# A change to a kernel

A Trainium2 kernel in Tile. Each change is traced through the code before it is run; then its result is given, and at the end why.

## The reference

~~~python
import jax, jax.numpy as jnp
from jax import lax
import numpy as np
D_MODEL = 1024
BATCH = 1
SEQ = 1024
DEPTH = 1
CHUNK = 64
Q_BLOCK = 128
SB_HEADS = 8
SB_HEAD_DIM = 64
SB_WIDTH = SB_HEADS * SB_HEAD_DIM
HG_HEADS = 4
HG_HEAD_DIM = 128
HG_WIDTH = HG_HEADS * HG_HEAD_DIM
N_BRANCH = 2
D_FF = 4 * D_MODEL
IN_COLS = 3 * SB_WIDTH + 4 * HG_WIDTH + N_BRANCH * D_MODEL
EPS = 1e-6
kernel_name = "hybrid_stickbreak_hgrn2_gated_merge"
def rmsnorm(x, g):
    xf = x.astype(jnp.float32)
    y = xf * lax.rsqrt(jnp.mean(xf * xf, axis=-1, keepdims=True) + EPS)
    return y * g.astype(jnp.float32)
def split_heads(t, n_heads):
    b, s, w = t.shape
    return t.reshape(b, s, n_heads, w // n_heads).transpose(0, 2, 1, 3)
def merge_heads(t):
    b, h, s, d = t.shape
    return t.transpose(0, 2, 1, 3).reshape(b, s, h * d)
def stick_breaking_attention(q, k, v):
    b, h, s, dh = q.shape
    nb = s // Q_BLOCK
    scale = dh ** -0.5
    qb = q.reshape(b, h, nb, Q_BLOCK, dh).transpose(2, 0, 1, 3, 4)
    kpos = jnp.arange(s)
    def block(args):
        qi, i = args
        qpos = i * Q_BLOCK + jnp.arange(Q_BLOCK)
        z = jnp.einsum('bhqd,bhkd->bhqk', qi, k) * scale
        mask = kpos[None, :] < qpos[:, None]
        log_beta = jax.nn.log_sigmoid(z)
        log_rem = jnp.where(mask, log_beta - z, 0.0)
        between = lax.cumsum(log_rem, axis=3, reverse=True) - log_rem
        w = jnp.where(mask, jnp.exp(log_beta + between), 0.0)
        return jnp.einsum('bhqk,bhkd->bhqd', w, v)
    out = lax.map(block, (qb, jnp.arange(nb)))
    return out.transpose(1, 2, 0, 3, 4).reshape(b, h, s, dh)
def hgrn2_chunkwise(q, k, v, log_f):
    b, h, s, dk = q.shape
    dv = v.shape[-1]
    nc = s // CHUNK
    def to_chunks(t):
        return t.reshape(b, h, nc, CHUNK, t.shape[-1]).transpose(2, 0, 1, 3, 4)
    qc, kc, vc, gc = to_chunks(q), to_chunks(k), to_chunks(v), to_chunks(log_f)
    causal = jnp.arange(CHUNK)[:, None] >= jnp.arange(CHUNK)[None, :]
    def step(state, inp):
        qi, ki, vi, gi = inp
        bcum = jnp.cumsum(gi, axis=2)
        diff = bcum[:, :, :, None, :] - bcum[:, :, None, :, :]
        decay = jnp.exp(jnp.where(causal[:, :, None], diff, -jnp.inf))
        scores = jnp.einsum('bhtd,bhsd,bhtsd->bhts', qi, ki, decay)
        o = jnp.einsum('bhts,bhse->bhte', scores, vi) \
            + jnp.einsum('bhtd,bhde->bhte', qi * jnp.exp(bcum), state)
        b_last = bcum[:, :, -1:, :]
        k_dec = ki * jnp.exp(b_last - bcum)
        state = jnp.exp(b_last[:, :, 0, :])[..., None] * state \
            + jnp.einsum('bhsd,bhse->bhde', k_dec, vi)
        return state, o
    s0 = jnp.zeros((b, h, dk, dv), jnp.float32)
    _, o = lax.scan(step, s0, (qc, kc, vc, gc))
    return o.transpose(1, 2, 0, 3, 4).reshape(b, h, s, dv)
def hybrid_layer(x, layer, norm1_g, w_in, b_gate, lb_logits, hg_norm_g, w_o_sb, w_o_hg, w_out,
                 norm2_g, w_ff1, w_ff2):
    f32 = jnp.float32
    xn = rmsnorm(x, norm1_g[layer])
    u = xn @ w_in[layer].astype(f32)
    c = np.cumsum([SB_WIDTH, SB_WIDTH, SB_WIDTH, HG_WIDTH, HG_WIDTH, HG_WIDTH, HG_WIDTH, D_MODEL])
    q_sb, k_sb, v_sb, f_raw, i_hg, q_hg, g_hg, gate_sb, gate_hg = jnp.split(u, list(c), axis=-1)
    o_sb = stick_breaking_attention(split_heads(q_sb, SB_HEADS), split_heads(k_sb, SB_HEADS),
                                    split_heads(v_sb, SB_HEADS))
    o_sb = merge_heads(o_sb)
    lb_all = jnp.cumsum(jax.nn.softmax(lb_logits.astype(f32), axis=0), axis=0)
    lb = lb_all[layer]
    sig = jax.nn.sigmoid(f_raw)
    f = lb + (1.0 - lb) * sig
    log_f = jnp.log(f)
    k_hg = (1.0 - lb) * jax.nn.sigmoid(-f_raw)
    o_hg = hgrn2_chunkwise(split_heads(jax.nn.silu(q_hg), HG_HEADS), split_heads(k_hg, HG_HEADS),
                           split_heads(i_hg, HG_HEADS), split_heads(log_f, HG_HEADS))
    o_hg = rmsnorm(o_hg, hg_norm_g[layer].reshape(HG_HEADS, 1, HG_HEAD_DIM))
    o_hg = merge_heads(o_hg) * jax.nn.silu(g_hg)
    bg = b_gate[layer].astype(f32)
    g_a = jax.nn.sigmoid(gate_sb + bg[:D_MODEL])
    g_b = jax.nn.sigmoid(gate_hg + bg[D_MODEL:])
    merged = g_a * (o_sb @ w_o_sb[layer].astype(f32)) + g_b * (o_hg @ w_o_hg[layer].astype(f32))
    h = x.astype(f32) + merged @ w_out[layer].astype(f32)
    hn = rmsnorm(h, norm2_g[layer])
    a = jnp.square(jax.nn.relu(hn @ w_ff1[layer].astype(f32)))
    h = h + a @ w_ff2[layer].astype(f32)
    return h
def setup_inputs(seed: int = 0) -> dict:
    key = jax.random.key(seed)
    ks = jax.random.split(key, 14)
    f32 = jnp.float32
    def nrm(k, shape, fan_in):
        return jax.random.normal(k, shape, f32) * (fan_in ** -0.5)
    return {
        "x": jax.random.normal(ks[0], (BATCH, SEQ, D_MODEL), f32),
        "norm1_g": 1.0 + 0.05 * jax.random.normal(ks[1], (DEPTH, D_MODEL), f32),
        "w_in": nrm(ks[2], (DEPTH, D_MODEL, IN_COLS), D_MODEL),
        "b_gate": 0.05 * jax.random.normal(ks[3], (DEPTH, N_BRANCH * D_MODEL), f32),
        "lb_logits": 0.5 * jax.random.normal(ks[4], (DEPTH + 1, HG_WIDTH), f32),
        "hg_norm_g": 1.0 + 0.05 * jax.random.normal(ks[5], (DEPTH, HG_WIDTH), f32),
        "w_o_sb": nrm(ks[6], (DEPTH, SB_WIDTH, D_MODEL), SB_WIDTH),
        "w_o_hg": nrm(ks[7], (DEPTH, HG_WIDTH, D_MODEL), HG_WIDTH),
        "w_out": nrm(ks[8], (DEPTH, D_MODEL, D_MODEL), D_MODEL),
        "norm2_g": 1.0 + 0.05 * jax.random.normal(ks[9], (DEPTH, D_MODEL), f32),
        "w_ff1": nrm(ks[10], (DEPTH, D_MODEL, D_FF), D_MODEL),
        "w_ff2": nrm(ks[11], (DEPTH, D_FF, D_MODEL), D_FF),
        "final_g": 1.0 + 0.05 * jax.random.normal(ks[12], (D_MODEL,), f32),
    }
def reference(x, norm1_g, w_in, b_gate, lb_logits, hg_norm_g, w_o_sb, w_o_hg, w_out,
              norm2_g, w_ff1, w_ff2, final_g):
    h = x.astype(jnp.float32)
    for layer in range(DEPTH):
        h = hybrid_layer(h, layer, norm1_g, w_in, b_gate, lb_logits, hg_norm_g, w_o_sb, w_o_hg,
                         w_out, norm2_g, w_ff1, w_ff2)
    return rmsnorm(h, final_g).astype(x.dtype)
_drawn_inputs = setup_inputs
def setup_inputs(seed=0):
    import zlib
    import numpy as np
    out = dict(_drawn_inputs(seed))
    spreads = {}
    factors = {'b_gate': 6.422, 'lb_logits': 2.921, 'hg_norm_g': 3.533}
    for name, (base, spread) in spreads.items():
        noise = np.random.default_rng([zlib.crc32(name.encode()), seed]).standard_normal(out[name].shape)
        drawn = base * np.exp(spread * noise) if base else spread * noise
        out[name] = __import__('jax').numpy.asarray(drawn.astype(out[name].dtype))
    for name, factor in factors.items():
        out[name] = (out[name] * factor).astype(out[name].dtype)
    return out
~~~

## The kernel

This version passes the check below. Parts that the changes do not touch are left out, as marked.

~~~python
from collections import deque
from contextlib import ExitStack
import concourse.bass as bass
import concourse.tile as tile
from concourse import mybir
from concourse._compat import with_exitstack
from concourse.masks import make_identity
F32 = mybir.dt.float32
F32R = mybir.dt.float32r
I32 = mybir.dt.int32
U8 = mybir.dt.uint8
AF = mybir.ActivationFunctionType
# ... lines 13 to 16 left out
P = 128
T = 1024
D = 1024
NT = T // P
KT = D // P
# ... lines 22 to 25 left out
NHG = 4
FF = 4096
NG = FF // 512
EPS = 1e-6
C_Q, C_K, C_V = 0, 512, 1024
C_F, C_I, C_QH, C_GH = 1536, 2048, 2560, 3072
C_GA, C_GB = 3584, 4608
# ... lines 33 to 50 left out
):
# ... lines 52 to 54 left out
    W_IN, W_OSB, W_OHG, W_OUT = w_in[0], w_o_sb[0], w_o_hg[0], w_out[0]
# ... lines 56 to 58 left out
    cpool = ctx.enter_context(tc.tile_pool(name="consts", bufs=1))
    small = ctx.enter_context(tc.tile_pool(name="small", bufs=2))
    spool = ctx.enter_context(tc.tile_pool(name="slots", bufs=N_FULL))
    hpool = ctx.enter_context(tc.tile_pool(name="halves", bufs=N_HALF))
    wpool = ctx.enter_context(tc.tile_pool(name="wts", bufs=2))
    psum = ctx.enter_context(tc.tile_pool(name="psum", bufs=8, space=PSUM))
    def slot(name, dt=F32):
        return spool.tile([P, 1024], dt, tag="s", name=name)
# ... lines 67 to 75 left out
    def dram(name, shape):
        return scratch.tile(shape, F32, tag=name, name=name)
# ... lines 78 to 108 left out
    def load(dst, src):
        last_load[0] = after(nc.sync.dma_start(dst, src), last_load[0])
# ... lines 111 to 128 left out
    def mul(out, a, b):
        return nc.vector.tensor_tensor(out=out, in0=a, in1=b, op=ALU.mult)
    def halves():
        return ((i, slice(i * 512, (i + 1) * 512)) for i in range(2))
# ... lines 133 to 136 left out
        for _ in range(n):
# ... lines 138 to 145 left out
    NPR = 44
    prm = cpool.tile([P, NPR], F32, tag="prm", name="prm")
# ... lines 148 to 162 left out
    def turn_vectors(i, j):
        c0, n = (sum(n for _, n in v) for v in (vectors[:i], vectors[i:j]))
# ... lines 165 to 169 left out
    G1, G2, BG, LB0, LB1, HGN = 0, 8, 16, 32, 36, 40
# ... lines 171 to 243 left out
    def norm_transpose(acts, half, b0, n, between=None):
# ... lines 245 to 253 left out
        ahead = 6 if between else 0
# ... lines 255 to 258 left out
        for kt in range(KT):
# ... lines 260 to 267 left out
            in_turn(
                "dve",
                nc.vector.scalar_tensor_tensor(
# ... lines 271 to 274 left out
                    op0=ALU.mult,
# ... lines 276 to 278 left out
    class Quads:
# ... lines 280 to 282 left out
        def part(t, pr, n):
            return t.rearrange("p (k t) -> p k t", k=2)[:, :, pr * P : (pr + n) * P]
        def fill(self, q, b0, src, name):
            for kp in range(KT // 2):
# ... lines 287 to 303 left out
                if q == 0:
                    self.split(1 + kp // 2, kp % 2, self.raw[q, kp], b0, 2)
        def split(self, i, kp, src, pr=0, n=4):
            if (i, kp) not in self.hl:
                self.hl[i, kp] = tuple(slot(f"sq{n_}{i}{kp}", F32R) for n_ in "hl")
            h, l = (self.part(t, pr, n) for t in self.hl[i, kp])
            self.last_lo = hi_lo(h, l, self.part(src, pr, n))
        def sums(self, pr, n, first=True, then=True):
            r = self.raw
            def tt(out, a, b, op):
                after(
                    nc.vector.tensor_tensor(
                        out=self.part(out, pr, n),
                        in0=self.part(a, pr, n),
                        in1=self.part(b, pr, n),
# ... lines 319 to 322 left out
            for kp in range(2):
                if pr == 0 and first:
                    self.s1.append(slot(f"sq1{kp}"))
                if first:
# ... lines 327 to 332 left out
        def sum_form(self, i):
# ... lines 334 to 341 left out
            for kp in range(2):
                self.split(i, kp, src[kp])
        def form(self, i, k, c0=0, n=512):
            h, l = self.hl[i, k // 2]
            c = (k % 2) * 512 + c0
# ... lines 347 to 352 stand in the diff
        def __init__(self, name, pieces, wide=False):
            self.name = name
# ... lines 355 to 358 left out
        def load(self, upto=None):
            self.raw = self.raw or []
            for i, dmas in list(enumerate(self.pieces))[len(self.raw) : upto]:
                if i in self.roomy:
                    r = slot(f"{self.name}r{i}")
                else:
                    r = wpool.tile([P, 1024], F32, tag="raw", name=f"{self.name}r{i}")
                for lo_c, n, src in dmas:
                    kt = src.shape[1]
                    dst = r.rearrange("p (k c) -> p k c", k=kt)
                    load(dst[:, :, lo_c : lo_c + n], src)
                self.raw.append(r)
        def split(self, upto=None):
            self.load(upto)
            self.hl = self.hl or []
            for i, r in list(enumerate(self.raw))[len(self.hl) : upto]:
                if self.wide:
                    h = slot(f"{self.name}h{i}", F32R)
                    l = slot(f"{self.name}l{i}", F32R)
                else:
                    h = wpool.tile([P, 1024], F32R, tag="whi", name=f"{self.name}h{i}")
                    l = wpool.tile([P, 1024], F32R, tag="wlo", name=f"{self.name}l{i}")
                lo = after(after(hi_lo(h, l, r), last_lo[0]), attended[0])
                if self.name == "wf1":
                    after(lo, silu[0])
                self.hl.append((h, l))
    def cols_unit(name, parts):
        dmas, c = [], 0
        for mat, c0, n in parts:
            dmas.append((c, n, mat[:, c0 : c0 + n].rearrange("(k p) c -> p k c", p=P)))
            c += n
        return Unit(name, [dmas])
    class Stream:
# ... lines 392 to 396 left out
        def add(self, units, body):
            self.jobs.append((units, body))
            return len(self.jobs)
        def _start(self):
            units, body = self.jobs[self.pos]
            for u in units:
                u.split()
# ... lines 404 to 406 left out
        def prefetch(self):
            nxt = []
            for us, _ in self.jobs[self.pos + 1 :]:
                nxt += [u for u in us if u.hl is None]
                if len(nxt) >= 2:
# ... lines 412 to 418 stand in the diff
            if self.gen is None:
                if self.pos >= len(self.jobs):
# ... lines 421 to 427 left out
        def advance(self, n, upto):
            for _ in range(n):
                if self.pos >= upto or not self.step():
                    return
        def finish(self, upto):
            while self.pos < upto:
                if not self.step():
                    return
    st = Stream()
    def three(ps, wh, wl, xh, xl, first, last, goes_on=False):
        matmul(ps, wh, xh, start=first, stop=False, skip_group_check=goes_on)
        matmul(ps, wh, xl, start=False, stop=False, skip_group_check=goes_on)
        matmul(ps, wl, xh, start=False, stop=last, skip_group_check=goes_on)
    def proj_half(ps, hl, mov, nk, half, wcol=lambda k: k * P, ts=slice(0, 512)):
# ... lines 442 to 448 left out
    def proj_jobs(group, acts):
        def body():
            for half in range(2):
                for name, unit, ep in group:
                    ps = bank(f"{name}_{half}")
                    yield from proj_half(ps, unit.hl[0], acts.mov, KT, half)
                    ep(ps, half)
        return st.add([u for _, u, _ in group], body)
    def token_steps(name, unit, acts, tbs, epilogue, lo_last=False, n=256):
        pk = 1024 // n
        for tb in tbs:
            ps = bank(f"{name}_{tb}")[:, 0:n]
            for lo in (False, True) if lo_last else (None,):
                for kt in range(KT):
# ... lines 463 to 465 left out
                    if lo is None:
                        three(ps, sh, sl, wh[:, cs], wl[:, cs], kt == 0, kt == KT - 1)
                        if kt < KT - 1 and kt % pk == pk - 1:
                            yield
                    elif lo:
                        matmul(ps, sh, wl[:, cs], start=False, stop=kt == KT - 1)
# ... lines 472 to 478 left out
    def wide_unit(name, mat, c0, n=256):
        rows = 1024 // n * P
        return Unit(
            name,
            [
                [(0, n, mat[r : r + rows, c0 : c0 + n].rearrange("(k p) c -> p k c", p=P))]
# ... lines 485 to 488 left out
    xn = Acts("xn")
    def first_norms(tbs):
# ... lines 491 to 504 left out
        for tb in tbs:
            first = tb == tbs[0]
# ... lines 507 to 529 left out
    def v_epilogue(quad):
        def ep(ps, tb):
# ... lines 532 to 540 left out
    def qk_epilogue(h):
        def ep(ps, half):
# ... lines 543 to 563 left out
    class FirstUnit(Unit):
        def load(self, upto=None):
            if self.raw is None:
                r = wpool.tile([P, 1024], F32, tag="raw", name=f"{self.name}r0")
                dst = r.rearrange("p (k c) -> p k c", k=KT)
                for ks in (slice(0, 4), slice(4, 8)):
                    for c, n, src in self.pieces[0]:
                        load(dst[:, ks, c : c + n], src[:, ks])
                self.raw = [r]
                self.hl = [
                    tuple(
                        wpool.tile([P, 1024], F32R, tag=n, name=f"{self.name}{n}")
                        for n in ("whi", "wlo")
                    )
                ]
        def split(self, part=None):
            if part is None:
                return
            cs = slice(part * 512, (part + 1) * 512)
            (h, l), r = self.hl[0], self.raw[0]
            hi_lo(h[:, cs], l[:, cs], r[:, cs])
    def first_job():
        name, u_qk, ep = qk_item(0)
# ... lines 587 to 603 left out
    j_qk = {0: j_first}
    for h in range(1, NHS):
        j_qk[h] = proj_jobs([qk_item(h)], xn)
# ... lines 607 to 612 left out
    def scores(h, qb):
# ... lines 614 to 618 left out
        for s0 in range(0, nk, step):
# ... lines 620 to 630 left out
            c0, e = int(s0 == 0), m - (s0 + m == nk)
# ... lines 632 to 640 left out
    def weights(h, qb):
# ... lines 642 to 645 left out
        for i, (a, b) in enumerate(parts):
            rr = rm[:, a:b][:, ::-1]
            sc = nc.vector.tensor_tensor_scan(
# ... lines 649 to 701 left out
    def values(h, qc):
# ... lines 703 to 727 left out
        to_come[h] = to_come.get(h, NT // 2) - 1
        if r and to_come[h] == 0:
            od[pair] = dram(f"od{pair}", [P, 1024])
            nc.gpsimd.dma_start(od[pair], osb.pop(pair))
    hg, ohg = {}, {}
    hg_sum, hg_level = [None], [None]
    def hg_slot(h, key, half):
        if half == 0:
            hg[h, key] = slot(f"{key}{h}")
        return hg[h, key][:, half * 512 : (half + 1) * 512]
    def f_epilogue(h):
        def ep(ps, half):
            pp, k = hg_slot(h, "pp", half), hg_slot(h, "k", half)
            nc.scalar.activation(k, ps, AF.Sigmoid, scale=-1.0)
            nc.scalar.activation(pp, ps, AF.Sigmoid)
            nc.vector.tensor_scalar(
                out=k, in0=k, scalar1=oml[:, h : h + 1], scalar2=None, op0=ALU.mult
            )
            nc.vector.tensor_scalar(
                out=pp,
                in0=pp,
                scalar1=oml[:, h : h + 1],
                scalar2=lb[:, h : h + 1],
                op0=ALU.mult,
                op1=ALU.add,
            )
        return ep
    class ByParts(Unit):
        def split(self, upto=None):
            self.load()
            if self.hl is None:
                self.hl = []
            else:
                Unit.split(self, upto)
    u_i = wide_unit("wi", W_IN, C_I, HGW)
    u_i.__class__ = ByParts
    def i_job():
        unit = u_i
        vs = []
        def ep(ps, tb):
            for h in range(NHG):
                if tb == 0:
                    vs.append(slot(f"v{h}"))
                    hg[h, "v"] = vs[h]
# ... lines 772 to 774 left out
        return st.add([unit], lambda: token_steps("pji", unit, xn, range(NT), ep, n=HGW))
    def silu_epilogue(h, key):
        def ep(ps, half):
            t = hg_slot(h, key, half)
# ... lines 779 to 796 stand in the diff
    def make_masks():
        mscr = slot_n("mscr", 4 * P, I32)
# ... lines 799 to 802 left out
        after(nc.vector.tensor_tensor(out=m_gt, in0=m_x, in1=m_s, op=ALU.is_gt), bounded[0])
        after(nc.vector.tensor_scalar(out=m_odd, in0=m_s, scalar1=1, scalar2=None, op0=ALU.bitwise_and), bounded[0])
        nc.vector.tensor_tensor(out=m_x, in0=m_x, in1=m_s, op=ALU.bitwise_xor)
        def add_mask(l, m_if):
# ... lines 807 to 810 left out
            made = nc.vector.scalar_tensor_tensor(
                out=m, in0=m_s, scalar=1.0, in1=m_if, op0=ALU.is_equal, op1=ALU.mult
            )
            masks.append(m)
# ... lines 815 to 817 left out
        mul(m_odd, m_odd, m_gt)
# ... lines 819 to 825 left out
    def hg_levels(h):
        dec, k, q = (hg[h, n] for n in ("pp", "k", "q"))
        sc = hg[h, "sc"] = slot(f"sc{h}")
        def scores_of(name):
            open_block("main")
            banks = []
            for half in range(2):
# ... lines 833 to 836 left out
                banks.append(S)
            return banks
        def pairs_of(name, n, *products):
            t, h_, l_ = (slot_n(f"{name}_{x}", n, d) for x, d in zip("xhl", (F32, F32R, F32R)))
            for (a, b, w), (i, cs) in zip(products, halves()):
                x = mul(t[:, cs].rearrange("p (n c) -> p n c", c=w) if w else t[:, 0:n], a, b)
                after(x, turn_lo[0] if "sd0" in name else None)
            return name, n, h_, l_, x, hi_lo(h_, l_, t)
        def sums_of(pairs):
# ... lines 846 to 848 left out
            for c0 in range(0, n, 512):
                S = bank(f"{name}_{c0}")
                matmul(S, ones, h_[:, c0 : c0 + 512], start=True, stop=False)
                matmul(S, ones, l_[:, c0 : c0 + 512], start=False, stop=True)
                banks.append(S)
# ... lines 854 to 856 left out
        def lay(mask, S, H):
            right = sc.rearrange("p (c n two h) -> p c n two h", c=NT, two=2, h=H)[:, :, :, 1]
# ... lines 859 to 862 left out
        def diagonal(sums, behind=None):
            for i, cs in halves():
                after(mul(chunks(sc[:, cs]), chunks(sums[i]), over_chunks(ident)), behind)
        pairs = pairs_of(f"sd{h}", T, (k, q, 0))
        for _, cs in halves():
            after(mul(q[:, cs], q[:, cs], dec[:, cs]), pairs[4])
        if h == 0:
            u_i.split(1)
        yield
        for l in range(7):
# ... lines 873 to 877 left out
            if l == 0:
# ... lines 879 to 881 left out
                if h == 0:
                    u_i.split(2)
            elif l == 1:
                if h == 0:
                    u_i.split(3)
# ... lines 887 to 892 left out
                if h == 0:
                    u_i.split()
# ... lines 895 to 907 left out
            for half_, cs in halves():
                kv, qv, dv = (blocks_of(t[:, cs], H) for t in (k, q, dec))
                left, right = (dv[:, :, i, H - 1 : H] for i in range(2))
                mul(kv[:, :, 0, :], kv[:, :, 0, :], right.to_broadcast([P, n, H]))
                mul(qv[:, :, 1, :], qv[:, :, 1, :], left.to_broadcast([P, n, H]))
                hg_level[0] = mul(right, right, left)
# ... lines 914 to 922 left out
            elif l == 2:
                for m, S in zip(masks[-2:], sums):
                    lay(m, S, 2)
            if l < 2:
                pass
            elif l < 5:
                for half_, cs in halves():
                    nc.vector.copy_predicated(
                        chunks(sc[:, cs]), over_chunks(masks[l - 1]), chunks(banks[half_])
                    )
            else:
                for i, b in enumerate(blocks):
                    src = S[0:H].rearrange("p (c b t) -> p c b t", c=NT, t=H)[:, :, i, :]
# ... lines 936 to 942 stand in the diff
        open_block("main")
        for half in range(2):
# ... lines 945 to 951 left out
        st.finish(j_i)
        open_block("main")
        for half in range(2):
# ... lines 955 to 959 left out
            for j in range(4 - half):
# ... lines 961 to 965 left out
                else:
                    hg_sum[0] = nc.vector.scalar_tensor_tensor(
# ... lines 968 to 971 left out
                        op0=ALU.mult,
# ... lines 973 to 976 left out
        for half in range(2):
# ... lines 978 to 980 left out
            on = slot_n(f"hon{h}_{half}", 512)
            for j in range(4):
                c = 4 * half + j
                cs, js = slice(c * P, (c + 1) * P), slice(j * P, (j + 1) * P)
                matmul(po[:, js], sc[:, cs], v[:, cs], start=True, stop=c == 0)
                if c:
                    matmul(po[:, js], qh[:, cs], Ss[:, cs], start=False, stop=True)
            for j in range(4):
                js = slice(j * P, (j + 1) * P)
                nc.scalar.activation(on[:, js], po[:, js], AF.Square, accum_out=ssq[:, j : j + 1])
            rstd = inv_rms(ssq, 4, 1.0 / P, f"hn{h}_{half}")
            mul(chunks(on), chunks(po), rstd.unsqueeze(2).to_broadcast([P, 4, P]))
            ons.append(on)
            yield
        for half, cs in halves():
            open_block("main")
            pot = bank(f"pot{h}_{half}")
# ... lines 998 to 1013 stand in the diff
            self.t = {}
        def put(self, i, src, behind=None):
            h, l = slot(f"{self.name}h{i}", F32R), slot(f"{self.name}l{i}", F32R)
            after(hi_lo(h, l, src), behind)
            self.t[i] = (h, l)
# ... lines 1019 to 1022 left out
    a_sb, a_hg = Split("asb"), Split("ahg")
    mgs = Acts("ms")
    def half(name, dt=F32):
        return hpool.tile([P, 512], dt, tag="h", name=name)
    def add(out, a, b):
# ... lines 1028 to 1035 stand in the diff
    fd = {m: [dram(f"fd{m}{kp}", [P, 2, 512]) for kp in range(2)] for m in ("1", "2", "3", "4", "a")}
    def out_block(i, j):
        return W_OUT[i * 512 : (i + 1) * 512, j * 512 : (j + 1) * 512]
# ... lines 1039 to 1045 left out
                    rs = slice(r * P, (r + 1) * P)
                    after(nc.gpsimd.dma_start(tw[i][rs], src[rs], accum_op=op), lastsel[0])
                    yield
# ... lines 1049 to 1055 stand in the diff
        def __init__(self, cb):
            dmas = [
                [(0, P, W_IN[:, gate_cols(w, cb)].rearrange("(k p) c -> p k c", p=P))]
                for w in range(2)
            ]
            super().__init__(f"wga{cb}", dmas)
        def split(self):
            if self.hl is not None:
                return
            self.load()
            ra, rb = self.raw
            h, l = (
                wpool.tile([P, 1024], F32R, tag=t, name=f"{self.name}{t}") for t in ("whi", "wlo")
            )
            hi_lo(h, l, ra)
            sub(rb, ra, rb)
            sub(rb[:, 512:], rb[:, 512:], rb[:, 0:512])
            self.hl = [(h, l)]
        def split_t(self):
            if len(self.hl) == 1:
# ... lines 1076 to 1082 stand in the diff
            wh, wl = u.hl[wt]
            for k in range(4):
                c = (w0 + k) * P
                xh, xl = xn.mov(k0 + k, half_)
                three(
                    ps, wh[:, c : c + P], wl[:, c : c + P], xh, xl, start and k == 0, k == 3, True
                )
                if k % 2 == 1:
                    yield
# ... lines 1092 to 1098 stand in the diff
                load(osb[cb - 3], od[cb - 3])
# ... lines 1100 to 1107 stand in the diff
            add(p14, p1, p4)
            if cb == 3 or cb == KT - 1:
# ... lines 1110 to 1118 stand in the diff
    def load_g1(cb):
        g1r[cb] = half(f"g1r{cb}")
        load(g1r[cb], gd[cb])
    forms, whole = {}, {}
    WAIT = 5
    def whole_input(i, j):
        for kp in range(2):
            h, l = (t.bitcast(F32) for t in xn.t[i, 2 * j + kp])
            nc.gpsimd.dma_start(l, h, accum_op=ALU.add)
            whole[i, j, kp] = l
    def sum_forms():
        raw = whole
        def split(m, kp, src):
            forms[m, kp] = tuple(slot(f"gs{n}{m}{kp}", F32R) for n in "hl")
            hi_lo(*forms[m, kp], src)
# ... lines 1134 to 1137 left out
        for kp in range(2):
# ... lines 1139 to 1145 left out
            split(6, kp, s2[kp])
            yield
        for kp in range(2):
            split(5, kp, s1[kp])
            yield
        for kp in range(2):
            s3 = slot(f"gs3{kp}")
            sub(s3, raw[0, 0, kp], raw[1, 0, kp])
# ... lines 1154 to 1161 stand in the diff
            yield
# ... lines 1163 to 1169 stand in the diff
        def body():
            if cp == 0:
                side.append(sum_forms())
            for j in range(2):
                cb = 2 * cp + j
                if 1 < cb + 1 < KT:
                    load_g1(cb + 1)
                g1 = g1r[cb]
                for i, cs in halves():
# ... lines 1179 to 1181 left out
                    ):
                        next(side[0], None)
                        yield
                    if i == 0:
                        mul(g1, ps, g1)
                        nc.gpsimd.dma_start(yd[cb][:, i, :], g1)
                    else:
                        y = half(f"ys{cb}")
# ... lines 1190 to 1204 stand in the diff
            self.cb = cb
        def load(self):
            cb = self.cb
            self.raw = [
                wpool.tile([P, 1024], F32, tag="raw", name=f"wg{cb}r{i}") for i in range(2)
            ]
            for i, s_, which in ((0, 0, 0), (0, 1, 1), (1, 1, 1)):
                load(
                    self.raw[i][:, s_ * 512 : (s_ + 1) * 512].rearrange("p (k c) -> p k c", k=4),
                    W_IN[i * 512 : (i + 1) * 512, gate_cols(which, cb)].rearrange(
# ... lines 1215 to 1220 stand in the diff
                W_OHG[:, cb * P : (cb + 1) * P].rearrange("(k p) c -> p k c", p=P),
# ... lines 1222 to 1230 stand in the diff
            s0, s1 = slice(0, 512), slice(512, 1024)
            first = behind if self is gates_in[1] else None
            after(sub(r0[:, s0], r0[:, s1], r0[:, s0]), first)
            sub(r1[:, s0], r1[:, s1], r0[:, s0])
            h, l = (
                wpool.tile([P, 1024], F32R, tag=t, name=f"{t}g{cb}") for t in ("whi", "wlo")
            )
            after(hi_lo(h, l, r1), behind)
            self.w = {6: (h[:, s0], l[:, s0]), 3: (h[:, s1], l[:, s1])}
            sub(r0[:, s1], r1[:, s1], r0[:, s1])
# ... lines 1241 to 1246 stand in the diff
        def product(self, i, ps, start):
            open_block("fill")
# ... lines 1249 to 1254 left out
        def hg_product(self, i):
            open_block("fill")
            ps = bank(f"pyh{self.cb}_{i}")
            for _ in proj_half(ps, self.hg, a_hg.mov, 4, i):
# ... lines 1259 to 1265 stand in the diff
            self.u2 = half(f"gu{self.cb}")
            self.u2_sum = add(self.u2, self.p[:, 0:512], self.X)
            while owed_lo:
                after(owed_lo.pop()(), self.u2_sum)
# ... lines 1270 to 1272 left out
        def x7(self):
# ... lines 1274 to 1276 left out
            add(p1, p1, self.X)
            add(p14, p14, self.X)
# ... lines 1279 to 1284 stand in the diff
            mul(p1, p1, ps)
            add(y, y, p1)
            self.out(1, y)
        def y3(self):
            self.product(3, self.Y, False)
# ... lines 1290 to 1295 stand in the diff
            add(y, y, self.u2)
            self.out(0, y)
        def out(self, i, y):
            kp, j = self.cb // 2, self.cb % 2
            if i == 0:
# ... lines 1301 to 1304 left out
                owed_lo.append(lambda: self.late_form(lo_sub(l, y, h), y))
            if self.cb < 4:
                return
            def put(m, t):
                nc.gpsimd.dma_start(fd[m][kp - 2][:, j, :], t)
            a, b = gp[self.cb - 4].y, self.y
            a11, a21, a12, a22 = (t[:, c : c + 512] for t in (a, b) for c in (0, 512))
            if i == 1:
                s1 = half(f"fs1{self.cb}")
                sub(s1, a21, a22)
                put("a", a22)
                sub(a21, a11, a21)
                sub(a11, s1, a11)
                if self.cb == KT - 1:
                    last_form.update({"3": a21, "2": a11})
                else:
                    put("3", a21)
                    put("2", a11)
                put("1", s1)
        def late_form(self, lo, y):
            kp, j = self.cb // 2, self.cb % 2
            if self.cb >= 4:
                add(y, y, gp[self.cb - 4].y[:, 0:512])
# ... lines 1328 to 1335 stand in the diff
            v.y5()
            if n:
                n.split(v.u2_sum)
                n.load_sums()
                if m:
                    m.load()
            else:
# ... lines 1343 to 1350 stand in the diff
    hres = []
    hn = Quads()
    hsrc, hd = {}, {}
    g2b = [None]
    def norm2_token(tb):
# ... lines 1356 to 1359 left out
        for i, cs in enumerate(cuts):
# ... lines 1361 to 1367 left out
            sums.append(ssq)
        r = inv_rms(sums, 1, 1.0 / D, f"n2_{tb}")
        yield
        for cs in cuts:
            turn_dve(
                nc.vector.scalar_tensor_tensor(
                    out=hsrc[tb][:, cs], in0=hres[tb][:, cs], scalar=r, in1=g2b[0][:, cs],
                    op0=ALU.mult, op1=ALU.mult,
                )
            )
        hd[tb] = dram(f"hd{tb}", [P, D])
# ... lines 1379 to 1384 left out
    def out_operands(w=(), m=(), behind=False):
        for n in w:
            out_form[n] = out_unit(n, tw[int(n)] if len(n) == 1 else out_block(int(n[0]) - 1, int(n[1]) - 1))
            out_form[n].split()
        for n in m:
            merged[n] = []
            raw = []
            for kp in range(2):
                if kp and n in last_form:
                    r = half(f"m{n}r{kp}")
                    load(r, fd[n][kp][:, 0])
                else:
                    r = slot(f"m{n}r{kp}")
                    load(r.rearrange("p (k t) -> p k t", k=2), fd[n][kp])
                h, l = slot(f"m{n}h{kp}", F32R), slot(f"m{n}l{kp}", F32R)
                merged[n].append((h, l))
                raw.append((h[:, : r.shape[1]], l[:, : r.shape[1]], r))
# ... lines 1402 to 1404 left out
            def split(raw=raw):
                for h, l, r in raw:
                    hi_lo(h, l, r)
            if behind:
                return split
            split()
# ... lines 1411 to 1497 left out
    class UpPair:
        def __init__(self, j):
            self.j = j
        def load(self):
            self.raw = []
            for i in range(2):
                if self.j < 3:
                    r = slot(f"w1_{self.j}r{i}")
                else:
                    r = wpool.tile([P, 1024], F32, tag="raw", name=f"w1_{self.j}r{i}")
                r = r.rearrange("p (k c) -> p k c", k=4)
                src = W_F1[i * 512 : (i + 1) * 512, self.j * 256 : (self.j + 1) * 256]
                load(r, src.rearrange("(k p) c -> p k c", p=P))
                self.raw.append(r)
        def split(self):
            self.split_b11()
            self.split_b2()
# ... lines 1515 to 1561 left out
        def product(self, i, ps, start, stop=False, c0=0, n=512, ks=range(4)):
# ... lines 1563 to 1569 left out
        def put(self, m, t, n=1):
            dst = ad[self.j // 2][:, m - 1 : m - 1 + n, self.j % 2, :]
            nc.sync.dma_start(dst, t.rearrange("p (m t) -> p m t", m=n))
        def w1(self, c0=0, n=512):
# ... lines 1574 to 1579 left out
        def w2(self, c0=0, n=512, ks=range(4)):
# ... lines 1581 to 1703 left out
        for n, cs in (
            (n, slice(h.start + p * 512 // parts, h.start + (p + 1) * 512 // parts))
            for p in range(parts)
            for n, h in halves()
        ):
# ... lines 1709 to 1734 left out
        for m, b0, b1, _ in GROUPS[gi]:
# ... lines 1736 to 1777 left out
    def down_products(c, tb, m, sh, sl, th, tl, c0=0, n=512, first=0, last=NCH - 1):
# ... lines 1779 to 1781 left out
        ts_, cs = slice(tb * P, (tb + 1) * P), slice(c0, c0 + n)
# ... lines 1783 to 1787 left out
    def land(m, tb, part=slice(0, 512)):
        for q, sign in LANDS[m]:
            h = hres[2 * tb + int(q[0]) - 1]
            c0 = (int(q[1]) - 1) * 512
# ... lines 1792 to 1794 left out
    def mlp_down():
        for i, (gi, c) in enumerate(steps):
# ... lines 1797 to 1807 left out
            else:
                for tb in range(3):
# ... lines 1810 to 1812 left out
                    if tb == 2:
                        y = slot(f"y{NT - 3}")
                        nc.gpsimd.tensor_tensor(
                            out=y[:, 512:1024], in0=hres[NT - 3][:, 512:1024],
                            in1=gfb[0][:, 512:1024], op=ALU.mult,
# ... lines 1818 to 1825 left out
                for part in (slice(0, 256), slice(256, 512)):
                    down_products(c, 3, *ops[i][0], part.start, 256, first=c)
# ... lines 1828 to 1833 left out
            if i < NT - 1:
                for tb in (0, 1) if i == 0 else (i + 1,):
                    hres[tb] = slot(f"hb{tb}")
                    load(hres[tb], hd[in_half(tb)])
            if gi == 1 and c == 0:
                gfb[0] = slot("gf")
                load(gfb[0], final_g.partition_broadcast(P))
            if last and c < 4:
# ... lines 1842 to 1845 left out
                mul(hres[2 * c + 1][:, 0:512], hres[2 * c + 1][:, 0:512], gfb[0][:, 0:512])
# ... lines 1847 to 1849 left out
    u_qk0.load()
    u_v0.roomy = (1,)
    u_v0.load(1)
    load_x(2)
    u_v0.load()
# ... lines 1855 to 1857 left out
    turns["on"] = True
# ... lines 1859 to 1861 left out
    norm_transpose(xn, 0, 0, 2, lambda: keep_warm(1))
    st.advance(4, 1)
    u_v0.split()
    norm1((2, 3))
    st.advance(3, 1)
    norm_transpose(xn, 0, 2, 2)
    st.advance(5, 1)
    norm1(range(4, NT))
    st.advance(4, 1)
    norm_transpose(xn, 1, 0, 4)
    turns["on"] = False
# ... lines 1873 to 1875 left out
    st.advance(11, j_qk[0])
    scores(*items[0])
    weights(*items[0])
# ... lines 1879 to 1885 stand in the diff
    done = 0
    for i, it in enumerate(items):
        if i + 1 < len(items):
            weights(*items[i + 1])
        if i + 2 < len(items):
            st.finish(j_qk[items[min(i + 4, len(items) - 1)][0]])
            scores(*items[i + 2])
# ... lines 1893 to 1899 stand in the diff
            if before:
                values(*before)
        r = turn(*it, between)
        if i == len(items) - 2:
            attended[0] = turn_lo[0]
        if it[1] != NT - 1:
# ... lines 1906 to 1921 stand in the diff
            for g in (lev, tail):
                if next(g, StopIteration) is not StopIteration:
                    going = True
                    owed += FILL[h]
# ... lines 1926 to 1938 stand in the diff
    g2b[0] = slot("g2b")
    load(g2b[0], norm2_g[0].partition_broadcast(P))
# ... lines 1941 to 1944 left out
    def norm_to(tb):
        for _ in sides[tb]:
            pass
    for tb in range(NT):
# ... lines 1949 to 1952 left out
        if tb in (4, 6):
            turns["on"] = tb == 4
            hn.fill(0, tb - 4, hsrc, "hn")
            turns["on"] = True
    turns["on"] = False
    pairs[2].load()
    first[0].w1(0, 256)
    hn.fill(1, 0, hsrc, "hn")
    first[0].w1(256, 256)
    norm_to(NT - 1)
    first[1].w1()
# ... lines 1964 to 1966 left out
    first[0].w2()
    first[1].w2()
    for u in first:
        last_evac[0] = after(u.sum_hi(1), last_evac[0])
    hn.sums(2, 2, then=False)
    first[0].sum_lo(1)
    hn.sum_form(6)
    after(first[1].sum_lo(1), hn.last_lo)
    pairs[2].w1()
    for u in first:
        u.x6()
    first[0].sum_split(0)
    hn.sum_form(5)
    first[1].sum_hi(0)
    after(first[1].sum_lo(0), hn.last_lo)
    for u in first:
        u.y5()
    hn.sum_form(7)
    for u in first:
        u.x7()
    hn.sums(0, 4, first=False)
# ... lines 1988 to 1998 left out
def kernel(**inputs):
# ... lines 2000 to 2006 left out
    for name in _INS:
        a = _np.ascontiguousarray(inputs[name])
        arrays[f"in_{name}_dram"] = a
        args.append(
            nc.dram_tensor(
# ... lines 2012 to 2014 left out
    for i, (shape, dtype) in enumerate(_OUTS):
        dt = _mybir.dt.from_np(_np.dtype(dtype))
        args.append(nc.dram_tensor(f"out_{i}_dram", shape, dt, kind="ExternalOutput").ap())
# ... lines 2018 to 2022 left out
~~~

## The check

Each version is built for the chip and then run in the instruction-level simulator with its race detector on. The run must end, and the outputs must be finite and agree with the reference within bounds. A version can fail by a data race, a semaphore race, a deadlock, NaN or inf, wrong values, a read of memory that it has not written, or a refusal by the build. The simulator fills memory that was never written with NaN and refuses most reads of bytes that still belong to an earlier tile. Tile gives a tile its slot at its first write; tiles of one tag take their slots in the order in which the code first writes them, while other ready work may be reordered; a deadlock over slots is found when the kernel is built.

## Change 1, to the kernel above

~~~diff
--- before.py
+++ after.py
@@ -347,6 +347,7 @@
             return h[:, c : c + n], l[:, c : c + n]
     class Unit:
         late = False
+        ahead = True
         roomy = ()
         def split_t(self):
             pass
@@ -412,7 +413,8 @@
                     break
             if nxt:
                 nxt[0].split()
-                nxt[0].split_t()
+                if nxt[0].ahead:
+                    nxt[0].split_t()
             if len(nxt) > 1:
                 nxt[1].load()
         def step(self):
@@ -779,18 +781,17 @@
             nc.scalar.activation(t, ps, AF.Sigmoid)
             silu[0] = mul(t, ps, t)
         return ep
-    j_hg, j_q = {}, {}
-    def hg_jobs(h):
-        for key, c0, ep in (
-            ("f", C_F, f_epilogue(h)),
-            ("q", C_QH, silu_epilogue(h, "q")),
-            ("g", C_GH, silu_epilogue(h, "g")),
-        ):
-            u = cols_unit(f"w{key}{h}", [(W_IN, c0 + h * P, P)])
-            j_hg[h] = proj_jobs([(f"pj{key}{h}", u, ep)], xn)
-            if key == "q":
-                j_q[h] = j_hg[h]
-    hg_jobs(0)
+    j_f, j_q = {}, {}
+    def f_job(h):
+        u = cols_unit(f"wf{h}", [(W_IN, C_F + h * P, P)])
+        j_f[h] = proj_jobs([(f"pjf{h}", u, f_epilogue(h))], xn)
+    def q_job(h):
+        u = cols_unit(f"wq{h}", [(W_IN, C_QH + h * P, P)])
+        j_q[h] = proj_jobs([(f"pjq{h}", u, silu_epilogue(h, "q"))], xn)
+    for h in range(2):
+        f_job(h)
+        q_job(h)
+    q_job(2)
     ones = cpool.tile([P, P], F32R, tag="ones", name="ones")
     nc.gpsimd.memset(ones.bitcast(F32), 1.0)
     masks = []
@@ -936,7 +937,8 @@
                     nc.scalar.copy(chunks(sc)[b : b + H, :, b + H : b + 2 * H], src)
             yield
     def hg_tail(h):
-        dec, k, q, g, v, sc = (hg.pop((h, n)) for n in ("pp", "k", "q", "g", "v", "sc"))
+        dec, k, q, v, sc = (hg.pop((h, n)) for n in ("pp", "k", "q", "v", "sc"))
+        on_t = slot(f"on{h}")
         fc = small.tile([P, NT], F32, tag="fc", name=f"fc{h}")
         nc.vector.tensor_copy(fc, chunks(dec)[:, :, P - 1])
         kh, qh, ktk, Ss = k, q, dec, k
@@ -998,16 +1000,11 @@
             for j in range(4):
                 js = slice(j * P, (j + 1) * P)
                 transpose(pot[:, js], ons[half][:, js])
-            nc.vector.scalar_tensor_tensor(
-                out=g[:, cs],
-                in0=pot,
-                scalar=prm[:, HGN + h : HGN + h + 1],
-                in1=g[:, cs],
-                op0=ALU.mult,
-                op1=ALU.mult,
+            nc.scalar.activation(
+                on_t[:, cs], pot, AF.Copy, scale=prm[:, HGN + h : HGN + h + 1]
             )
             yield
-        ohg[h] = g
+        ohg[h] = on_t
     class Split:
         def __init__(self, name):
             self.name = name
@@ -1028,8 +1025,9 @@
         return nc.vector.tensor_tensor(out=out, in0=a, in1=b, op=ALU.add)
     def sub(out, a, b):
         return nc.vector.tensor_tensor(out=out, in0=a, in1=b, op=ALU.subtract)
-    pd = [dram(f"pd{cb}", [P, 2, 512]) for cb in range(KT)]
-    gd = [dram(f"gd{cb}", [P, 512]) for cb in range(KT)]
+    NG = KT + 2
+    pd = [dram(f"pd{cb}", [P, 2, 512]) for cb in range(NG)]
+    gd = [dram(f"gd{cb}", [P, 512]) for cb in range(NG)]
     yd = [dram(f"yd{cb}", [P, 2, 512]) for cb in range(KT)]
     tws = dram("tw", [512, 4, 512])
     tw = {i: tws[:, i - 1, :] for i in range(1, 5)}
@@ -1049,7 +1047,10 @@
     def gate_bias(which, cb):
         return prm[:, BG + which * KT + cb : BG + which * KT + cb + 1]
     def gate_cols(which, cb):
-        c0 = (C_GA, C_GB)[which] + cb * P
+        if cb < KT:
+            c0 = (C_GA, C_GB)[which] + cb * P
+        else:
+            c0 = C_GH + (2 * (cb - KT) + which) * P
         return slice(c0, c0 + P)
     class RawUnit(Unit):
         late = True
@@ -1076,7 +1077,8 @@
                 t = slot(f"{self.name}t", F32R)
                 self.hl.append((t[:, 0:512], t[:, 512:]))
                 hi_lo(*self.hl[1], self.raw[1][:, 512:])
-    raw_units = [RawUnit(cb) for cb in range(KT)]
+    raw_units = [RawUnit(cb) for cb in range(NG)]
+    raw_units[KT].ahead = False
     def raw_job(cb):
         u = raw_units[cb]
         def steps_of(ps, wt, w0, half_, k0, start):
@@ -1092,7 +1094,7 @@
         def body():
             p1, p14, g1 = (half(f"{n}_{cb}") for n in ("p1", "p14", "g1"))
             ps, p4 = bank(f"pga{cb}"), bank(f"pgq{cb}")
-            if cb >= 6:
+            if 6 <= cb < KT:
                 load_g1(cb - 6)
             if 3 <= cb < KT - 1:
                 osb[cb - 3] = slot(f"osr{cb}")
@@ -1100,8 +1102,7 @@
             yield from steps_of(ps, 0, 0, 0, 0, True)
             hi_behind[0] = nc.scalar.copy(p1, ps)
             nc.scalar.dma_start(pd[cb][:, 0, :], p1)
-            if cb == 0:
-                u.split_t()
+            u.split_t()
             st.prefetch()
             hi_behind[0] = None
             yield from steps_of(p4, 1, 0, 1, 4, True)
@@ -1110,9 +1111,13 @@
                 whole_input(1, int(cb == KT - 1))
             nc.gpsimd.dma_start(pd[cb][:, 1, :], p14)
             yield from steps_of(ps, 0, 4, 0, 4, False)
-            nc.scalar.activation(g1, ps, AF.Sigmoid, bias=gate_bias(0, cb))
-            (nc.gpsimd if cb < 2 else nc.scalar).dma_start(gd[cb], g1)
-            if cb >= 4:
+            if cb < KT:
+                nc.scalar.activation(g1, ps, AF.Sigmoid, bias=gate_bias(0, cb))
+            else:
+                nc.scalar.activation(g1, ps, AF.Sigmoid)
+                mul(g1, ps, g1)
+            nc.scalar.dma_start(gd[cb], g1)
+            if 4 <= cb < KT:
                 a_sb.put(cb - 4, osb.pop(cb - 4))
         return st.add([u], body)
     side, g1r = [], {}
@@ -1154,8 +1159,8 @@
             yield
             split(7, kp, s3)
             yield
-        gp[0].load()
-        gp[0].load_sums()
+        gates_in[0].load()
+        gates_in[0].load_sums()
         for kp in range(2):
             s4 = slot(f"gs4{kp}")
             sub(s4, raw[0, 1, kp], s2[kp])
@@ -1163,7 +1168,7 @@
             split(3, kp, s4)
             yield
         yield from range(4)
-        gp[0].split()
+        gates_in[0].split()
     def sb_job(cp):
         src = W_OSB[:, cp * 256 : (cp + 1) * 256].rearrange("(k p) c -> p k c", p=P)
         unit = Unit(f"wo0{cp}", [[(0, 256, src)]])
@@ -1190,15 +1195,13 @@
                         nc.scalar.copy(y, ps)
                         nc.scalar.dma_start(yd[cb][:, i, :], y)
         return st.add([unit], body)
-    j_raw = []
-    hg_jobs(1)
+    f_job(2)
     j_i = i_job()
-    j_raw.append(raw_job(0))
-    hg_jobs(2)
-    j_raw.append(raw_job(1))
-    j_raw.append(raw_job(2))
-    hg_jobs(3)
-    j_raw += [raw_job(cb) for cb in range(len(j_raw), KT)]
+    raw_job(KT)
+    f_job(3)
+    raw_job(KT + 1)
+    q_job(3)
+    j_raw = [raw_job(cb) for cb in range(KT)]
     j_sb = [sb_job(cp) for cp in range(4)]
     class GatePair:
         def __init__(self, cb):
@@ -1215,6 +1218,8 @@
                         "(k p) c -> p k c", p=P
                     ),
                 )
+            if cb >= KT:
+                return
             self.wo = half(f"wor{cb}")
             load(
                 self.wo.rearrange("p (k c) -> p k c", k=4),
@@ -1222,9 +1227,13 @@
             )
         def load_sums(self):
             cb = self.cb
-            self.p, self.y = slot(f"pr{cb}"), slot(f"yr{cb}")
-            for t, d in ((self.p, pd), (self.y, yd)):
-                load(t.rearrange("p (k t) -> p k t", k=2), d[cb])
+            self.p = slot(f"pr{cb}")
+            load(self.p.rearrange("p (k t) -> p k t", k=2), pd[cb])
+            if cb >= KT:
+                load_g1(cb)
+                return
+            self.y = slot(f"yr{cb}")
+            load(self.y.rearrange("p (k t) -> p k t", k=2), yd[cb])
         def split(self, behind=None):
             cb = self.cb
             r0, r1 = self.raw
@@ -1241,6 +1250,8 @@
             h, l = (slot(f"tg{n}{cb}", F32R) for n in "hl")
             after(hi_lo(h, l, r0), behind)
             self.w.update({5: (h[:, s0], l[:, s0]), 7: (h[:, s1], l[:, s1])})
+            if cb >= KT:
+                return
             h, l = (half(f"wo{n}{cb}", F32R) for n in "hl")
             hi_lo(h, l, self.wo)
             self.hg = h, l
@@ -1259,7 +1270,17 @@
                 pass
             return ps
         def gate(self, t, which):
-            nc.scalar.activation(t, t, AF.Sigmoid, bias=gate_bias(which, self.cb))
+            if self.cb < KT:
+                nc.scalar.activation(t, t, AF.Sigmoid, bias=gate_bias(which, self.cb))
+            else:
+                s = half(f"gs{self.cb}")
+                nc.scalar.activation(s, t, AF.Sigmoid)
+                mul(t, t, s)
+        def gated(self, which, first, second):
+            h = 2 * (self.cb - KT) + which
+            for (_, cs), t in zip(halves(), (first, second)):
+                mul(ohg[h][:, cs], ohg[h][:, cs], t)
+            a_hg.put(h, ohg[h])
         def x6(self):
             self.X = bank(f"gX{self.cb}")
             self.product(6, self.X, True)
@@ -1279,6 +1300,9 @@
             self.gate(p1, 1)
             self.gate(p14, 0)
         def late_half(self):
+            if self.cb >= KT:
+                self.gated(0, g1r[self.cb], self.p[:, 512:1024])
+                return
             ps = self.hg_product(1)
             p1, p14, y = self.p[:, 0:512], self.p[:, 512:1024], self.y[:, 512:1024]
             mul(y, y, p14)
@@ -1290,6 +1314,9 @@
             add(self.u2, self.u2, self.Y)
             self.gate(self.u2, 1)
         def early_half(self):
+            if self.cb >= KT:
+                self.gated(1, self.u2, self.p[:, 0:512])
+                return
             ps = self.hg_product(0)
             y = self.y[:, 0:512]
             mul(self.u2, self.u2, ps)
@@ -1328,8 +1355,9 @@
                 nc.gpsimd.dma_start(fd["4"][kp - 2][:, j, :], y)
             return lo
     last_form, owed_lo = {}, []
-    gp = [GatePair(cb) for cb in range(KT)]
-    gates_in = [gp[4 * i + j] for j in range(4) for i in range(2)]
+    gp = [GatePair(cb) for cb in range(NG)]
+    gates_in = gp[KT:] + [gp[4 * i + j] for j in range(4) for i in range(2)]
+    SB_HELD = {KT: 2, KT + 1: 1, 0: 1}
     def gates():
         for v, n, m in zip(gates_in, gates_in[1:] + [None], gates_in[2:] + [None] * 2):
             v.x6()
@@ -1343,8 +1371,10 @@
                 out_form["11"].split(1)
                 last_lo[0] = v.u2_sum
                 out_form["11"].split()
+            st.advance(SB_HELD.get(v.cb, 0), j_sb[3])
             v.x7()
             v.late_half()
+            st.advance(SB_HELD.get(v.cb, 0), j_sb[3])
             v.y3()
             v.early_half()
         owed_lo.pop()()
@@ -1879,7 +1909,7 @@
     st.advance(1, j_qk[0])
     scores(*items[1])
     st.finish(j_qk[0])
-    n_fill = 9 * (j_q[1] - j_qk[0]) + 9
+    n_fill = 9 * (j_q[2] - j_qk[0]) + 9
     n_first = 3
     ready = deque()
     wsums = out_weight_sums()
@@ -1893,7 +1923,7 @@
         if i % 2 == 1:
             next(wsums, None)
         want = n_first + (i + 1) * (n_fill - n_first) // len(items)
-        st.advance(want - done, j_q[1])
+        st.advance(want - done, j_q[2])
         done = want
         before = ready.popleft() if ready else None
         def between():
@@ -1906,16 +1936,16 @@
             between()
         if r:
             ready.append(r)
-    st.finish(j_q[1])
-    st.advance(1, j_hg[1])
+    st.finish(j_q[2])
+    st.advance(1, j_f[2])
     while ready:
         values(*ready.popleft())
-    FILL = (3.75, 3.3, 2.7, 2.5, 2.9)
+    FILL = (3.4, 2.6, 2.3, 2.2, 2.7)
     owed = 0.0
     for h in range(NHG + 1):
         lev = hg_levels(h) if h < NHG else iter(())
         tail = hg_tail(h - 1) if h > 0 else iter(())
-        upto = (j_hg[2], j_hg[3], j_raw[5], j_sb[1], j_sb[3])[h]
+        upto = (j_f[3], j_raw[1], j_raw[5], j_sb[1], j_sb[2])[h]
         going = True
         while going:
             going = False
@@ -1926,13 +1956,13 @@
                     st.advance(int(owed), upto)
                     owed -= int(owed)
         if h + 1 < NHG:
-            st.finish(j_hg[h + 1])
-        if h > 1:
-            a_hg.put(h - 2, ohg[h - 2], hg_level[0])
-    a_hg.put(NHG - 1, ohg[NHG - 1])
-    st.finish(j_sb[3])
+            st.finish(max(j_f[h + 1], j_q[h + 1]))
+    st.finish(j_sb[2])
+    for _ in side[0]:
+        pass
     gates_in[1].load()
     gates()
+    st.finish(j_sb[3])
     first = pairs[:2]
     turns["on"], turns["act"], turns["dve"] = True, None, None
     out_start()
~~~

### Trace

1. Hunks in order.
 - `Unit.ahead`, and `prefetch` guarded by it: decides whether a raw unit's `split_t` (tag "s") is made early.
 - `hg_jobs` becomes `f_job`/`q_job`; the per-head g jobs vanish.
 - `hg_tail`: new slot `on{h}`; the gating `scalar_tensor_tensor` becomes an ACT Copy with a per-partition scale.
 - `NG = KT + 2`; `pd`, `gd` get ten entries; `gate_cols` maps cb 8, 9 onto the `C_GH` columns.
 - `raw_units`, `raw_job`: ten units; silu instead of biased sigmoid for cb 8, 9; `u.split_t()` always called; all `gd` stores now on the ACT queue.
 - `sum_forms` loads and splits `gates_in[0]`, now `gp[8]`.
 - Job order: f2, i, raw8, f3, raw9, q3, raw0..7, sb0..3.
 - `GatePair`: early returns for cb >= 8, new `gated`, half `gs{cb}`.
 - `gates()`: order 8, 9, 0, 4, 1, 5, 2, 6, 3, 7; `SB_HELD` advances `j_sb[3]`.
 - Driver: pacing, `st.finish(j_sb[2])`, drain of `side[0]`, `gates()`, then `st.finish(j_sb[3])`.

2. Do the new column ranges fit? For cb = 8, `which` 0 and 1 give 3072 and 3200; for cb = 9, 3328 and 3456, ending at 3584 = `C_GA`. The four g heads are covered exactly, and `h = 2 * (self.cb - KT) + which` maps back to heads 0..3.

3. Is the new ACT write legal? `on_t[:, cs]` is SBUF fp32, `pot` is PSUM, and `scale=prm[...]` is a [128,1] operand. The Trainium skill's ScalarE page allows pointer scale and PSUM input. The product norm times weight times silu(g) is then finished in `gated`.

4. Are both silu halves formed with the right roles? The old roles were `g1r` and `p14` for gate 0, `u2` and `p1` for gate 1. `late_half` calls `gated(0, g1r[cb], self.p[:, 512:1024])`, and `early_half` calls `gated(1, self.u2, self.p[:, 0:512])`. Both match. `gate` makes the sigmoid in a separate half `s` before `mul(t, t, s)`, so the input survives.

5. Are `ohg[0..3]` and `a_hg` there in time? All tails end in the h loop before `gates()`. `a_hg.put` occurs for heads 0, 1 at v = 8 and 2, 3 at v = 9; the first `hg_product` is in `late_half` of gp[0], third. `load_g1(8)` reads `gd[8]`, stored by raw8 long before. These reads have earlier writers.

6. Is `side[0]` there for `for _ in side[0]`? It is appended in the body of `sb_job(0)`, and `st.finish(j_sb[2])` has run that job. Draining it reaches `gates_in[0].split()`, so gp[8] has its weights.

7. Next, `j_sb[3]`, job cp = 3, which makes cb 6 and 7. Formerly it finished before `gates()`; now only `j_sb[2]` does. The advances are `SB_HELD.get(v.cb, 0)` twice per pair: 2 + 2 for gp[8], 1 + 1 for gp[9], 1 + 1 for gp[0], 8 steps in all. Is 8 enough for the whole job?

8. The body has 2 values of j and 2 halves, each with a loop that yields inside, then the writing code: `mul(g1, ps, g1)` and the yd store for i = 0, `nc.scalar.copy(y, ps)` and `nc.scalar.dma_start(yd[cb][:, i, :], y)` for i = 1. The loop's source and `proj_half` are left out, so the yields per half need evidence. `n_fill = 9 * (...)` budgets 9 steps per job; a projection with KT = 8 and two halves at one yield per two k gives 8 yields plus the closing step, 9. `steps_of` shows the same rhythm, `if k % 2 == 1: yield`, including k = 3.

9. With four k per half that gives 2 yields, 8 for the job. A second check: the earlier version drained `sum_forms` only by `next(side[0], None)` in these loops. Its visible yields are 2 for form 6, 2 for form 5, 4 for form 7, at least 2 for form 3 and 4 from `yield from range(4)`, at least 14 with more lines hidden. One yield per half would give only 16 nexts over four jobs, at the edge; two give 32. Two fits better, though the line itself is not printed.

10. Hand run: step 1 reaches the first yield of cb 6, i = 0; step 3 emits that half's `yd[6][:, 0]`; step 5 emits `yd[6][:, 1]`; step 7 emits `yd[7][:, 0]`; step 8 stops at the last yield of cb 7, i = 1. The copy and the store of `yd[7][:, 1, :]` need a ninth step. No later `SB_HELD` entry exists, so it comes only at `st.finish(j_sb[3])`, after `gates()`.

11. Who reads those bytes? When v = gp[3], n = gp[7], and `n.load_sums()` executes `load(self.y..., yd[cb])` on the whole `yd[7]`. In program order the store to its second half comes later, so Tile orders the store behind the load rather than the load behind the store. The load takes 512 unwritten columns per partition, which `late_half` of gp[7] then multiplies. By contrast `yd[6]` is complete after step 5 and its load at v = gp[2] is sound.

12. Could slots fail earlier? `wo03` takes `whi`/`wlo` from `wpool`, bufs=2, along with g8 and g9. If prefetch made wo03 first, `g9`'s write waits until wo03 or g8 releases its slot, and some of the wo03 matmuls are emitted after g9's `x6`. TensorE work that is ready may be reordered ahead of it, so this need not close a cycle; what `open_block` adds is left out. A deadlock is possible, not shown.

13. `NG` shadows the module's `NG = FF // 512`. No other printed line of the kernel reads it, so nothing follows.

14. Weighing: the gate remapping, silu and roles hold. The most definite fault is the one-step shortfall: 8 advances against 8 yields plus a tail, leaving `yd[7][:, 1]` unwritten when gp[7] loads it. It rests on the inferred yield count, and it does not depend on schedule. The slot cycle over `whi` ranks second. The forecast is a read of never-written scratch memory.

Verdict before the run: it reads memory that it has not written, or goes out of bounds (chance of passing: 27 in 100).

### Result

The version produced NaN or inf.

~~~text
NonfiniteError: yd7_130 has 65536 nan elements, 50%
~~~

## Trying a fix

Steps 10 and 11 found it. `yd7_130` is the scratch tile `yd[7]`, [128, 2, 512], or 131072 elements. The 65536 NaN elements, 50%, are the size of `yd[7][:, 1, :]`, whose store needs the ninth step, while `SB_HELD` grants eight before gp[7] loads it.

~~~diff
--- before.py
+++ after.py
@@ -1358,5 +1358,5 @@
     gp = [GatePair(cb) for cb in range(NG)]
     gates_in = gp[KT:] + [gp[4 * i + j] for j in range(4) for i in range(2)]
-    SB_HELD = {KT: 2, KT + 1: 1, 0: 1}
+    SB_HELD = {KT: 2, KT + 1: 1, 0: 2}
     def gates():
         for v, n, m in zip(gates_in, gates_in[1:] + [None], gates_in[2:] + [None] * 2):
~~~

The grants become 4, 2 and 4, ten in all, and `advance` stops at the end of the job. The last copy and store then precede `gp[7].load_sums()`. The new risk is the half `ys7`, now written while gp[0], gp[4] and gp[1] hold halves, about seven together; gp[4] with `fs14` seems to need as many. A different order of PSUM banks or a second hidden fault could still fail it, but passing is likelier. Chance of passing: 77 in 100.

The patched version passed the check.

The run confirms that two more granted steps complete `yd[7]` before its load; it was not run on a chip. The patch cures the fault and keeps the job spread over `gates()`, giving up no part of the change. That the ninth step is the one needed rests on the left-out loop and `proj_half`; the run shows only that ten suffice. The half-slot count in the forecast was an estimate, and no slot fault arose.

## Why change 1 failed

The rule that decides the case is that a producer must be emitted before its reader; a store that comes later in program order can only be ordered behind the load. This follows from the code. Before the change `st.finish(j_sb[3])` stood ahead of `gates()` and protected the load. A chip would be harmed (not run): it would read whatever the DRAM scratch held, and `late_half` would use it.

The trace in hindsight. The forecast was right in its cause: scratch that was never written is read, and the check reported it as NaN. Steps 10 and 11 decided it, and they hold.

Steps 8 and 9 inferred the yield count, since the loop's source and `proj_half` are left out. Exactly one missing half supports the inference: if every half has the same number of yields and the first step already runs the body, eight steps complete three halves but not four only with two yields per half.

Step 12 left a slot cycle over `whi` open. The failing run got past the build, and the patched version keeps the same job order and `wpool` use, so no such deadlock arose in either.

To carry over. When a job that was finished before a loop is instead spread over it by a fixed number of steps, count the steps against the job's yields plus its closing code, and find the first reader of each store it still owes.
